# A change to a kernel

A Trainium2 kernel in Tile for eight cores. Each change is traced through the code before it is run; then its result is given, and at the end why.

## The inputs

From the reference program:

~~~python
D_MODEL = 2048
BATCH = 1
SEQ = 256
DEPTH = 1
A_HEAD_DIM = 128
A_WIDTH = D_MODEL // 2
A_HEADS = A_WIDTH // A_HEAD_DIM
A_CHUNK = 64
B_HEAD_DIM = 128
B_WIDTH = D_MODEL // 2
B_HEADS = B_WIDTH // B_HEAD_DIM
Q_BLOCK = 128
D_FF = -(-(8 * D_MODEL) // (3 * 256)) * 256
N_IN = 4 * A_WIDTH + 3 * B_WIDTH + B_HEADS + 2 * D_MODEL
RMS_EPS = 1e-6
CHUNK = 64
N_META = 16
D_RWKV = 1024
RWKV_HEAD = 64
N_RWKV_HEADS = D_RWKV // RWKV_HEAD
D_DECAY_LORA = 64
D_AAA_LORA = 64
D_CONV = 1024
CONV_GROUP = 64
CONV_WIDTH = 3
LNX_EPS = 64e-5
RW_COLS = 4 * D_RWKV + D_DECAY_LORA + D_AAA_LORA
CV_COLS = 4 * D_CONV
IN_COLS = RW_COLS + CV_COLS
D_MIX = D_RWKV + D_CONV
_drawn_inputs = setup_float32
def setup_float32(seed=0):
    out = dict(first_inputs(seed))
    for name, value in second_inputs(seed + 1).items():
        if name != "x":
            out[name + "_2"] = value
    return out
def setup_float32(seed=0):
    import zlib
    import numpy as np
    out = dict(_drawn_inputs(seed))
    spreads = {}
    factors = {'hgrn_norm_w': 4.455,
     'norm_mix_post': 2.983,
     'norm_ffn_pre': 3.057,
     'norm_ffn_post': 13.102,
     'w_lora_up_2': 5.448,
     'a0_2': 7.629,
     'k_k_2': 200.0,
     'k_a_2': 5.451,
     'lnx_g_2': 19.465,
     'lnx_b_2': 200.0,
     'b_fox_f': 5.033}
    for name, (base, spread) in spreads.items():
        noise = np.random.default_rng([zlib.crc32(name.encode()), seed]).standard_normal(out[name].shape)
        drawn = base * np.exp(spread * noise) if base else spread * noise
        out[name] = __import__('jax').numpy.asarray(drawn.astype(out[name].dtype))
    for name, factor in factors.items():
        out[name] = (out[name] * factor).astype(out[name].dtype)
    return out
def setup_inputs():
    return {k: jnp.asarray(v).astype(jnp.bfloat16) for k, v in setup_float32(0).items()}
~~~

## The kernel

This version passes the check below. Parts that the changes do not touch are left out, as marked.

~~~python
import numpy as np
import ml_dtypes
import concourse.bass as bass
from concourse import mybir
bf = mybir.dt.bfloat16
f32 = mybir.dt.float32
AF = mybir.ActivationFunctionType
OP = mybir.AluOpType
AX = mybir.AxisListType
G = [list(range(8))]
EPS = 1e-6
LNX_EPS = 64e-5
DEC = float(np.exp(-0.5))
def input_shard_spec():
    A = ("core_a", "core_b", "hbm")
    return {
        "w_up_a": (None, None, A),
        "w_up_b": (None, None, A),
        "w_o": (None, None, A),
        "w_ffn_down": (None, None, A),
        "w_out_2": (None, None, A),
        "b_fox_f": (None, A),
# ... lines 23 to 59 left out
def kernel(tc, ins, outs):
    nc = tc.nc
    V, S, T, PL, SY = nc.vector, nc.scalar, nc.tensor, nc.gpsimd, nc.sync
# ... lines 63 to 65 left out
    def act(out, in_, func, **kw):
        return S.activation(out, in_, func, **kw)
    def hold(dma, trig):
        tc.add_manual_dep(dma.ins, trig.ins.name, mybir.DependencyInfo(mybir.DependencyClass.Sync, mybir.DependencyReason.DATA), reason="load")
    def group(*dsts, stream=None):
        kw = {} if stream is None else dict(stream=stream)
        return tc.collective(replica_groups=G, shared_outs=list(dsts), sems=len(dsts), **kw)
    def send(cc, i, dst, src, to="S p R f"):
        n = cc.remote_dma_broadcast_einops(dst, src, remote_sem=cc.sems[i], repeat="R p f -> " + to)
        cc.wait_inc(cc.sems[i], n, acquire=[dst])
        return cc.last_trigger
    turn = [0]
    def exchange(dst, src):
        turn[0] ^= 1
        with group(dst, stream="ab"[turn[0]]) as cc:
            return send(cc, 0, dst, src)
    with tc.sbuf_pool(name="sb", bufs=1) as SB, tc.psum_pool(name="pp", bufs=1) as PP:
        R0, R1, R2 = 0, 45120, 45120 + 24576
        RT = R2 + 45056
        RM = RT + 4 * 8192 + 8704
        KO = RM + 28672
        cur = {}
        def at(name, shape, dt, off):
            return SB.tile(shape, dt, name=name, offset=off)
        def bump(region, name, shape, dt):
            sz = int(np.prod(shape[1:])) * (2 if dt == bf or dt == mybir.dt.int16 else 4)
            sz = (sz + 31) // 32 * 32
            base, lim = {"RM": (RM, KO), "KO": (KO, 212832), "B2": (R1, RT), "HG": (R2 + 32768, RT), "T1": (RM + 12288, KO), "B3": (RM, KO), "FB": (RT + 24576, RT + 32768)}[region]
            o = cur.get(region, base)
            assert o + sz <= lim, (name, region, o + sz - lim)
            cur[region] = o + sz
            return SB.tile(shape, dt, name=name, offset=o)
        ring = {"ps": (0, 1, 2, 3, 4), "pj": (5, 6, 7)}
        nxt = {}
        def bank(tag):
            if tag[0] == "b":
                return tag
            nxt[tag] = (nxt.get(tag, -1) + 1) % len(ring[tag])
            return "b%d" % ring[tag][nxt[tag]]
        def ps(name="ps", tag="ps"):
            return PP.tile([128, 512], f32, name=name, tag=bank(tag), bufs=1)
        def psb(name="psb", tag="ps"):
            return PP.tile([128, 1024], bf, name=name, tag=bank(tag), bufs=1)
# ... lines 109 to 119 left out
        cb = bump("KO", "cb", [128, 896], bf)
# ... lines 121 to 123 left out
        S.dma_start(out=ca[:], in_=c1_d[:])
        S.dma_start(out=cd[:], in_=c3_d[:])
# ... lines 126 to 131 left out
        def vec(name, src, n):
            nonlocal nrow
            (S if nrow < 51 else PL).dma_start(out=(prow1 if nrow < 51 else prow)[nrow : nrow + n, :], in_=src)
            rows[name] = nrow
            nrow += n
# ... lines 137 to 144 left out
        SY.dma_start_transpose(out=xT[:, 0:8, :], in_=ins["x"][0, :, 0:1024])
        SY.dma_start_transpose(out=xT[:, 8:16, :], in_=ins["x"][0, :, 1024:2048])
# ... lines 147 to 166 left out
        A_ORD = (1, 0, 2, 3)
        def load_a(j):
            SY.dma_start(out=wa[:, :, j, :], in_=kp(win[:, bass.ds(pid * 128 + A_ORD[j] * 1024, 128)]))
        def load_b(j):
            SY.dma_start(out=wb[:, :, j * 128 : j * 128 + 128], in_=kp(win[:, bass.ds(pid * 128 + 4096 + j * 1024, 128)]))
        load_a(0)
        SY.dma_start_transpose(out=xo[:], in_=ins["x"][0, :, bass.ds(pid * 256, 256)])
        SY.dma_start_transpose(out=mT[:], in_=ins["meta_tokens_2"][:, :])
# ... lines 175 to 182 left out
        SY.dma_start(out=wg[:, :, 0:256], in_=kp(win[:, bass.ds(pid * 256 + 7176, 256)]))
        SY.dma_start(out=wg[:, :, 256:512], in_=kp(win[:, bass.ds(pid * 256 + 9224, 256)]))
        SY.dma_start(out=wub[:], in_=kp(ins["w_up_b"][0]))
        SY.dma_start(out=wua[:], in_=kp(ins["w_up_a"][0]))
        SY.dma_start(out=w2l[:], in_=kp(ins["w_in_2"][0][:, 4096:4224]))
        wfi = ins["w_ffn_in"][0]
        def load_wf(c, trig, q):
            half, nk, width, off = q % 2, (8, 4)[c], (256, 448)[c], (0, 256)[c]
            k0 = q // 2 * nk
            src = wfi[k0 * 128 : (k0 + nk) * 128, bass.ds(pid * 704 + half * 5632 + off, width)]
            hold(SY.dma_start(out=wfc[c][:, k0 : k0 + nk, half * width : half * width + width], in_=kp(src)), trig)
        ra = bump("KO", "ra", [128, 5 * 128], bf)
        ke, be, ve = (bump("KO", n, [128, 320], bf) for n in ("ke", "be", "ve"))
# ... lines 196 to 205 left out
        def col(name, i=0):
            return (pv1 if rows[name] < 51 else pv)[:, rows[name] + i : rows[name] + i + 1]
        def rsq(out, in_, scale, eps, bias=0.0):
            t = bump_tmp(in_)
            act(t, in_, AF.Ln, scale=scale, bias=eps_ap(eps))
            act(out, t, AF.Exp, scale=-0.5, bias=bias if bias == 0.0 else eps_ap(bias))
        epst = {}
        def eps_ap(v):
            if v not in epst:
                t = bump("KO", "eps%d" % len(epst), [128, 1], f32)
                V.memset(t[:], v)
                epst[v] = t
            return epst[v][:]
        lnt = [bump("KO", "lnt%d" % i, [128, 272], f32) for i in range(2)]
        lni = [0]
        def bump_tmp(in_):
            lni[0] ^= 1
            return lnt[lni[0]][0 : in_.shape[0], 0 : in_.shape[-1]]
# ... lines 224 to 236 left out
        r0 = bump("KO", "r0", [128, 256], f32)
        rsq(r0[:], pS[:, 0:256], 1.0 / 2048, EPS)
        lb = bump("KO", "lb", [128, 3], f32)
        V.tensor_tensor(lb[:, 2:3], col("lb", 1), col("lb", 0), OP.subtract)
        act(lb[:, 2:3], lb[:, 2:3], AF.Exp)
        V.tensor_scalar(lb[:, 2:3], lb[:, 2:3], 1.0, None, OP.add)
        V.reciprocal(lb[:, 0:1], lb[:, 2:3])
        V.tensor_scalar(lb[:, 1:2], lb[:, 0:1], -1.0, 1.0, OP.mult, OP.add)
        def m(name, w=256, dt=f32, n=128):
            return bump("RM", name, [n, w], dt)
        def hg(name, w=256, dt=f32):
            return bump("HG", name, [128, w], dt)
        def proj(w_of, out, N=256, rhs=h):
            for kt in range(16):
                T.matmul(out, w_of(kt), rhs[:, kt, 0:N], start=kt == 0, stop=kt == 15)
        def sigm(out, z, w, L):
            act(L, z, AF.Exp, scale=-1.0)
            act(L, L, AF.Ln, bias=1.0)
            act(out, L, AF.Exp, scale=-1.0)
        pz = ps(tag="pj")
        proj(lambda kt: wa[:, kt, 0, :], pz[:, 0:256])
# ... lines 258 to 265 left out
        V.tensor_scalar(z[:], z[:], -40.0, None, OP.max)
        act(e_[:], z[:], AF.Exp, scale=-1.0)
        act(L[:], e_[:], AF.Ln, bias=1.0)
        act(e_[:], e_[:], AF.Ln, scale=lb[:, 0:1], bias=1.0)
        kk_, b = m("kh"), m("b")
        V.tensor_tensor(e_[:], e_[:], L[:], OP.subtract)
        V.tensor_tensor_scan(b[:], onesf[:], e_[:], 0.0, OP.mult, OP.add)
        V.tensor_tensor(z[:], z[:], L[:], OP.add)
        act(kk_[:], z[:], AF.Exp, scale=-1.0)
        oml = lb[:, 1:2]
        for kt in range(16):
# ... lines 277 to 285 left out
        for t in range(2):
            act(vf[:, t * 128 : t * 128 + 128], pvv[:, t * 256 : t * 256 + 128], AF.Copy, scale=r0c[:, t : t + 1])
            V.scalar_tensor_tensor(ls[:, t : t + 1], pvv[:, t * 256 + 128 : t * 256 + 129], r0c[:, t : t + 1], bfox[:], OP.mult, OP.add)
        lx = m("lx", 4)
        V.tensor_scalar(lx[:, 0:2], ls[:], 0.0, None, OP.min)
        V.scalar_tensor_tensor(lx[:, 2:4], lx[:, 0:2], 2.0, ls[:], OP.mult, OP.subtract)
        act(lx[:, 2:4], lx[:, 2:4], AF.Exp)
        act(lx[:, 2:4], lx[:, 2:4], AF.Ln, bias=1.0)
        V.tensor_tensor(ls[:], lx[:, 0:2], lx[:, 2:4], OP.subtract)
        U = m("U", 256)
        PL.memset(U[:], 1.0)
# ... lines 297 to 308 left out
        Kt, Qt = [], []
        for li, B in enumerate((128, 64, 32, 16)):
            n = 128 // B
            d = hg("d%d" % li)
            b3, d3 = blk(b[:], 2 * B), blk(d[:], 2 * B)
            V.tensor_tensor(d3, b3, b3[:, :, B - 1 : B].broadcast_to([128, n, 2 * B]), OP.subtract)
            act(d3[:, :, 0:B], d3[:, :, 0:B], AF.Exp, scale=-1.0)
            act(d3[:, :, B : 2 * B], d3[:, :, B : 2 * B], AF.Exp)
            kt_, qt_ = hg("kt%d" % li, 256, bf), hg("qt%d" % li, 256, bf)
            k3, q3 = blk(kt_[:], 2 * B), blk(qt_[:], 2 * B)
# ... lines 319 to 346 left out
        P = m("P", 384, bf)
        S.copy(P[:], pl[:, 0:384])
        d = hg("dd")
        d3, b3 = blk(d[:], 16), blk(b[:], 16)
        V.tensor_tensor(d3, b3, b3[:, :, 7:8].broadcast_to([128, 16, 16]), OP.subtract)
        V.tensor_scalar(d[:], d[:], 85.0, -85.0, OP.min, OP.max)
        eq, ek = hg("eq"), hg("ek")
        act(eq[:], d[:], AF.Exp)
        act(ek[:], d[:], AF.Exp, scale=-1.0)
        qd, kd = m("qd", 256, bf), m("kd", 256, bf)
        V.tensor_tensor(qd[:], eq[:], qh[:], OP.mult)
# ... lines 358 to 370 left out
        for t in range(2):
            act(vh[:, t * 128 : t * 128 + 128], pi_[:, t * 128 : t * 128 + 128], AF.Copy, scale=r0c[:, t : t + 1])
        po = ps()
        v0, v1 = vh[:, 0:128], vh[:, 128:256]
# ... lines 375 to 381 left out
        for t in range(2):
            sl_ = slice(t * 256, t * 256 + 256)
            V.tensor_tensor(sc[:, sl_], cm[:, sl_], pc[:, 0:256], OP.subtract)
            T.matmul(psc[:, sl_], qk[:, t * 128 : t * 128 + 128], qk[:, 256:512], start=True, stop=True)
            V.scalar_tensor_tensor(sc[:, sl_], psc[:, sl_], 128.0 ** -0.5, sc[:, sl_], OP.mult, OP.add)
            V.tensor_reduce(mx[:, t : t + 1], sc[:, sl_], AX.X, OP.max, negate=True)
            act(pe[:, sl_], sc[:, sl_], AF.Exp, bias=mx[:, t : t + 1], accum_out=mx[:, 2 + t : 3 + t])
            V.reciprocal(mx[:, 4 + t : 5 + t], mx[:, 2 + t : 3 + t])
            V.tensor_scalar(pe[:, sl_], pe[:, sl_], mx[:, 4 + t : 5 + t], None, OP.mult)
        ptp = psb()
        pairs = [(0, 0), (1, 0), (1, 1)]
        for i, (t, s) in enumerate(pairs):
            T.transpose(ptp[:, i * 128 : i * 128 + 128], pe[:, t * 256 + s * 128 : t * 256 + s * 128 + 128], ident)
        pT = m("pT", 384, bf)
# ... lines 396 to 400 left out
        ob = m("ob", 256, bf)
        S.copy(ob[:], pf[:, 0:256])
        eb = at("eb", [128, 2048], bf, RT + 24576)
        ea = at("ea", [128, 2048], bf, RT + 24576 + 4096)
        e8 = lambda t: t[:].rearrange("p (r f) -> p r f", r=8)
        trb = exchange(e8(eb), ob[:])
# ... lines 407 to 413 left out
        osq = m("osq", 256, bf)
        act(osq[:], po[:, 0:256], AF.Square)
        pr = ps()
        T.matmul(pr[:, 0:256], ones, osq[:], start=True, stop=True)
        rs = gz
        rsq(rs[:], pr[:, 0:256], 1.0 / 128, EPS)
        V.tensor_tensor(rs[:], rs[:], sl[:], OP.mult)
        oa = m("oa", 256, bf)
        V.tensor_tensor(oa[:], po[:, 0:256], rs[:], OP.mult)
        trg = exchange(e8(ea), oa[:])
        em = at("em", [128, 2, 8, 256], bf, RT)
        gx_ = group(em[:, 0], em[:, 1], stream="b")
        gcc = gx_.__enter__()
        hold(SY.dma_start(out=wo[:], in_=kp(ins["w_o"][0])), trb)
        for q in (0, 2):
            load_wf(0, trg, q)
# ... lines 430 to 437 left out
        rm = bump("RM", "rm", [128, 16], f32)
        rsq(rm[:], pm[:, 0:16], 1.0 / 2048, EPS)
        mh = bump("KO", "mh", [128, 16, 16], bf)
        V.tensor_tensor(mh[:], mT[:], rm[:].unsqueeze(1).broadcast_to([128, 16, 16]), OP.mult)
# ... lines 442 to 459 left out
        for j in range(2):
            js = slice(j * 256, j * 256 + 256)
            for r in range(8):
                T.matmul(pua[j][:, 0:256], wua[:, r, j * 128 : j * 128 + 128], e8(ea)[:, r, :], start=r == 0, stop=r == 7)
            V.tensor_tensor(sgt[0][:, js], sgt[0][:, js], pua[j][:, 0:256], OP.mult)
            V.tensor_tensor(mg[:, js], sgt[0][:, js], sgt[1][:, js], OP.add)
            trg = send(gcc, j, em[:, j], mg[:, js])
            if j == 0:
                load_wf(0, trg, 1)
# ... lines 469 to 474 left out
        def first_px(i):
            for kt in range(16):
                T.matmul(pxp[:, i * 256 : i * 256 + 256], wfc[0][:, kt, i * 256 : i * 256 + 128], xw2[:, kt, :], start=kt == 0, stop=kt == 15)
            S.copy(px0[:, i * 256 : i * 256 + 256], pxp[:, i * 256 : i * 256 + 256])
        first_px(0)
        def tail(pz, xo_, wpost, wnext_o, e_dst, rtag, TB, KB, before, mid):
# ... lines 481 to 484 left out
            if True:
                cc = tcc if rtag == "2" else cc1
                for j in range(2):
                    js = slice(j * 256, j * 256 + 256)
                    act(zs[:, js], pz[j][:, 0:256], AF.Copy, scale=wnext_o(j))
                    trz = send(cc, j, e_dst[:, j], zs[:, js])
                    if rtag == "1" and j == 1:
                        load_wf(1, trz, 1)
                    act(st[:, 0, js], pz[j][:, 0:256], AF.Square)
                    V.scalar_tensor_tensor(st[:, 1, js], pz[j][:, 0:256], col(wpost, j), xo_[:, js], OP.mult, OP.mult)
                    if j == 0:
                        V.tensor_scalar(zw[:, js], pz[j][:, 0:256], col(wpost, j), None, OP.mult)
                        V.tensor_tensor(st[:, 2, js], zw[:, js], zw[:, js], OP.mult)
                    else:
                        act(st[:, 2, js], pz[j][:, 0:256], AF.Square, scale=col(wpost, j))
                before()
                row = bump(TB, "row" + rtag, [1, 768], bf)
                prs = [ps(), ps(), ps()]
                for i in range(3):
                    for j in range(2):
                        T.matmul(prs[i][0:1, 0:256], ones[:, 0:1], st[:, i, j * 256 : j * 256 + 256], start=j == 0, stop=j == 1)
                S.copy(row[:, 0:256], prs[0][0:1, 0:256])
                V.tensor_copy(row[:, 256:512], prs[1][0:1, 0:256])
                S.copy(row[:, 512:768], prs[2][0:1, 0:256])
                trg = send(cc, 2, rows8[:], row[:], "S (R p) f")
                (tgx if rtag == "2" else cx1).__exit__(None, None, None)
            V.tensor_scalar(zw[:, 256:512], pz[1][:, 0:256], col(wpost, 1), None, OP.mult)
            mid(0)
# ... lines 513 to 516 left out
            r16_ = bump(KB, "rb" + rtag, [128, 256], bf)
            rsq(r16_[:], pa[:, 0:256], 1.0 / 2048, EPS)
            mid(1)
            return r16_, zw, trg, pb2
        def tail_rr(r16_, pb2, Sprev, rtag, KB):
            r = bump(KB, "r" + rtag, [128, 256], f32)
            S.copy(r[:], r16_[:])
            Sn = bump(KB, "S" + rtag, [128, 256], f32)
            V.tensor_tensor(Sn[:], r[:], pb2[:, 256:512], OP.mult)
            V.scalar_tensor_tensor(Sn[:], pb2[:, 0:256], 2.0, Sn[:], OP.mult, OP.add)
            V.tensor_tensor(Sn[:], Sn[:], r[:], OP.mult)
            V.tensor_tensor(Sn[:], Sn[:], Sprev[:], OP.add)
            rr = bump(KB, "rr" + rtag, [128, 256], f32)
            rsq(rr[:], Sn[:], 1.0 / 2048, EPS)
            return r, rr, Sn
        wn1 = bump("KO", "wn1", [128, 10], f32)
# ... lines 533 to 544 left out
        def ffn0(j, i):
            for r in range(8):
                T.matmul(pj0[:, i * 256 : i * 256 + 256], wfc[0][:, 2 * r + j, i * 256 : i * 256 + 128], ezw[:, j, r, :], start=i + j + r == 0, stop=j == 1 and r == 7, skip_group_check=True)
        def ffn0_part(part):
            for j, i in (((0, 0),), ((0, 1), (1, 0), (1, 1)))[part]:
                ffn0(j, i)
        rows8s = {"1": bump("T1", "rows81", [8, 768], bf)}
        cx1 = group(ezw[:, 0], ezw[:, 1], rows8s["1"][:], stream="c")
        cc1 = cx1.__enter__()
        r1b, zw1, trg, pst1 = tail(pzz, xof, "wmp", lambda j: wn1[:, j : j + 1], ezw, "1", "T1", "KO", lambda: first_px(1), ffn0_part)
        for q in (2, 4, 6, 3, 5, 7):
            load_wf(1, trg, q)
        trows = trg
        h2 = at("h2", [128, 16, 256], bf, RT + 32768)
        h2v = h2[:].rearrange("p (r j) t -> p j r t", j=2)
        xw2v = xw2[:].rearrange("p (r j) t -> p j r t", j=2)
        def bc(ap, n):
            return ap.unsqueeze(1).broadcast_to([128, n, 256])
        for e, j, q in ((PL, 1, 1), (V, 0, 0), (V, 0, 1), (V, 1, 0)):
            k = slice(4 * q, 4 * q + 4)
            e.tensor_tensor(h2v[:, j, k, :], ezw[:, j, k, :], bc(r1b[:], 4), OP.mult)
            e.tensor_tensor(h2v[:, j, k, :], h2v[:, j, k, :], xw2v[:, j, k, :], OP.add)
        r1, rr1, S1 = tail_rr(r1b, pst1, Sx, "1", "KO")
        x1o = bump("KO", "x1o", [128, 512], f32)
        for j in range(2):
            js = slice(j * 256, j * 256 + 256)
            V.tensor_tensor(x1o[:, js], zw1[:, js], r1[:], OP.mult)
        V.tensor_tensor(x1o[:], x1o[:], xof, OP.add)
# ... lines 573 to 575 left out
        def load_wd(rs, trig):
            for r in rs:
                hold(SY.dma_start(out=wd[:, r, :, :], in_=wdn[r * 704 : r * 704 + 640, :].rearrange("(j p) c -> p j c", p=128)), trig)
        w2i = at("w2i", [128, 16, 1152], bf, R0)
        wq = ins["w_in_2"][0]
        order = [4096, 1024, 0, 2048, 3072, 4224, 5248, 6272, 7296]
        wo2 = at("wo2", [128, 16, 256], bf, R0 + 36864)
        def load2(i, trig):
            src = wq[:, bass.ds(pid * 128 + order[i], 128)]
            hold(SY.dma_start(out=w2i[:, :, i * 128 : i * 128 + 128], in_=kp(src)), trig)
        ktord = [2 * r + j for j in range(2) for r in range(8)]
        def ffn_mm(out, w_of, rhs):
            for n, kt in enumerate(ktord):
                T.matmul(out, w_of(kt), rhs(kt), start=n == 0, stop=n == 15)
        load_wd(range(8), trows)
        hold(SY.dma_start(out=wd5[:], in_=wdn.rearrange("(r q) c -> q r c", q=704)[640:704]), trows)
        hold(SY.dma_start(out=wl[0:64, :], in_=ins["w_lora_up_2"][0]), trows)
        hold(SY.dma_start(out=wl[64:128, :], in_=ins["a_lora_up_2"][0]), trows)
        cur["RM"] = RM
        eact = [bump("RM", "eact%d" % j, [128 if j < 5 else 64, 8, 256], bf) for j in range(6)]
        gbuf = [bump("FB", "gb%d" % i, [128, 256], f32) for i in range(2)]
        ubuf = [bump("FB", "ub%d" % i, [128, 256], f32) for i in range(2)]
# ... lines 598 to 601 left out
        for j in range(6):
            pj = ps(tag="pj") if j else pj0
            n = 128 if j < 5 else 64
            g_, u_, a_ = gbuf[j % 2], ubuf[j % 2], abuf[j]
            c, o_ = (0, j * 128) if j < 2 else (1, j * 128 - 256)
            wc, n_ = wfc[c], (256, 448)[c]
            rhs = lambda kt: h2[:, kt, :]
            if j == 0:
                pass
            elif j < 5:
                ffn_mm(pj[:, 0:256], lambda kt: wc[:, kt, o_ : o_ + 128], rhs)
                ffn_mm(pj[:, 256:512], lambda kt: wc[:, kt, n_ + o_ : n_ + o_ + 128], rhs)
                pg_, pu_ = pj[:, 0:256], pj[:, 256:512]
            else:
                ffn_mm(pj[:, 0:256], lambda kt: wf5[:, kt, :], rhs)
                pg_, pu_ = pj[0:64, 0:256], pj[64:128, 0:256]
            if j == 0:
                for i in range(2):
                    sl_ = slice(i * 256, i * 256 + 256)
                    V.tensor_tensor(u_[:], pj[:, sl_], r1b[:], OP.mult)
                    V.tensor_tensor(px0[:, sl_], px0[:, sl_], u_[:], OP.add)
# ... lines 623 to 625 left out
            if j < 5:
                V.tensor_tensor(u_[0:n], pu_, rr1[0:n], OP.mult)
            else:
                S.copy(u_[0:64], pu_)
                V.tensor_tensor(u_[0:64], u_[0:64], rr1[0:64], OP.mult)
            V.tensor_tensor(a_[0:n], g_[0:n], u_[0:n], OP.mult)
            if j == 2:
                zg = bump("FB", "zg", [128, 512], bf)
                x1g = at("x1g", [128, 8, 2, 256], bf, RT)
                for i in range(2):
                    js = slice(i * 256, i * 256 + 256)
                    zi = V.tensor_scalar(zg[:, js], x1o[:, js], col("gino", i), None, OP.mult)
                    if i == 0:
                        tc.keep_in_program_order(zi)
                x1f = x1g[:].rearrange("p r j t -> p r (j t)")
                with group(x1f, stream="c") as cc:
                    send(cc, 0, x1f, zg[:])
            trg = exchange(eact[j][:], a_[0:n])
            if j == 5:
                load2(1, trg)
                ef = at("ef", [128, 2, 8, 256], bf, RT + 8192)
                rows8s["2"] = at("rows82", [8, 768], bf, R0 + 36864)
                tgx = group(ef[:, 0], ef[:, 1], rows8s["2"][:], stream="c")
                tcc = tgx.__enter__()
        tc.keep_in_program_order(S.preload_act_table_set("natural_log_exp_and_others"))
        pfd = [ps(), ps()]
        for j in range(6):
            for jo in range(2):
                for r in range(8):
                    w_ = wd[:, r, j, jo * 128 : jo * 128 + 128] if j < 5 else wd5[:, r, jo * 128 : jo * 128 + 128]
                    T.matmul(pfd[jo][:, 0:256], w_, eact[j][:, r, :], start=j + r == 0, stop=j == 5 and r == 7)
        def w(name, width=320, dt=f32, n=128):
            sz = width * (2 if dt == bf else 4) + 32
            return bump("B2" if cur.get("B2", R1) + sz <= RT else "B3", name, [n, width], dt)
        pxs, pz2 = [w("pxs%d" % i, 272) for i in range(2)], []
        pxp2 = [None, None]
        wc2 = lambda i, kt: w2i[:, kt, i * 128 : i * 128 + 128] if i else w2l[:, kt, :]
        def second_px(i, part):
            if part == 0:
                pxp2[i] = ps(tag="pj")
            p = pxp2[i]
            for kt in range(8 * part, 8 * part + 8):
                T.matmul(p[:, 16:272], wc2(i, kt), x1g[:, kt // 2, kt % 2, :], start=kt == 0, stop=False, skip_group_check=True)
            for kt in range(8 * part, 8 * part + 8):
                T.matmul(p[:, 0:16], wc2(i, kt), mh[:, kt, :], start=False, stop=kt == 15, skip_group_check=True)
            if part:
                S.copy(pxs[i][:], p[:, 0:272])
        def second_z(i, j):
            if j == 0:
                pz2.append(ps(tag="pj"))
            for r in range(8):
                T.matmul(pz2[i][:, 0:256], wc2(i, 2 * r + j), ef[:, j, r, :], start=j + r == 0, stop=j == 1 and r == 7)
        r2b, zw2, trg, pst2 = tail(pfd, x1o[:], "wfp", lambda j: wn1[:, 4 + j : 5 + j], ef, "2", "B2", "B2", lambda: second_px(0, 0), lambda j: second_px(0, 1) if j == 0 else (second_z(0, 0), second_z(0, 1)))
        for i in (2, 3):
            load2(i, trg)
        hold(SY.dma_start(out=cb[:], in_=c2_d[:]), trg)
        for i in (4, 6, 7, 8, 5):
            load2(i, trg)
        gf = w("gf", 256, bf)
        hold(SY.dma_start(out=gf[:], in_=ins["norm_f_g_2"][None, :].broadcast_to([128, 256])), trg)
        hold(SY.dma_start(out=wo2[:], in_=kp(ins["w_out_2"][0])), trg)
        second_px(1, 0)
        second_px(1, 1)
# ... lines 689 to 694 left out
        om = w("om", 5)
        for i, nm in enumerate(("mul", "muk", "mur", "muv", "mug")):
            V.tensor_scalar(om[:, i : i + 1], col(nm), -1.0, 1.0, OP.mult, OP.add)
        oka = w("oka", 1)
        V.tensor_scalar(oka[:], col("k_a"), -1.0, 1.0, OP.mult, OP.add)
        sw, sa = w("sw"), w("sa", 272)
        kx, rx, vx = w("kx"), w("rx"), w("vx")
        kkr, bb = w("kkr"), w("bb")
        for t in (sw, kx, rx, vx, kkr, bb):
            PL.memset(t[:, 0:48], 0.0)
        D = slice(48, 320)
        RL = slice(64, 320)
# ... lines 707 to 710 left out
        PL.memset(Ws3[:, :, 0:1], 1.0)
        h3 = at("h3", [128, 16, 272], bf, RT + 32768)
        h3v = h3[:].rearrange("p (r j) t -> p j r t", j=2)
        x1gv = x1g[:].rearrange("p r j t -> p j r t")
        def h3_mul(e, j, q):
            k = slice(4 * q, 4 * q + 4)
            return e.tensor_tensor(h3v[:, j, k, 16:272], ef[:, j, k, :], bc(r2b[:], 4), OP.mult)
        def h3_add(e, j, q):
            k = slice(4 * q, 4 * q + 4)
            return e.tensor_tensor(h3v[:, j, k, 16:272], h3v[:, j, k, 16:272], x1gv[:, j, k, :], OP.add)
        def h3_part(e, j, q):
            m_ = h3_mul(e, j, q)
            if e is PL:
                tc.keep_in_program_order(m_)
            h3_add(e, j, q)
# ... lines 726 to 734 left out
        V.tensor_tensor(S2[:], S2[:], S1[:], OP.add)
        rsq(R3[:, 16:272], S2[:], 1.0 / 2048, EPS)
        tz = [w("tz%d" % i, 256) for i in range(2)]
        def shift(nm, i, raw, out):
            V.tensor_scalar(out, raw[:, 1:273], om[:, i : i + 1], None, OP.mult)
            V.scalar_tensor_tensor(out, raw[:, 0:272], col("mu" + nm), out, OP.mult, OP.add)
        def both(i):
            V.tensor_tensor(tz[i][:], pz2[i][:, 0:256], r2b[:], OP.mult)
            V.tensor_tensor(pxs[i][:, 16:272], pxs[i][:, 16:272], tz[i][:], OP.add)
# ... lines 744 to 749 left out
        h3_mul(V, 0, 0)
        act(lo[0:64], lo[0:64], AF.Exp, scale=-2.0)
        act(lo[0:64], lo[0:64], AF.Ln, bias=1.0)
        act(lo[0:64], lo[0:64], AF.Exp, scale=-1.0)
        ring["ps"], ring["pj"] = (0, 2, 3, 4), (5, 6, 1)
        prv = [(ps(tag="pj"), 2), (ps(tag="pj"), 3)]
        qk_ = lambda j, q: ktord[8 * j + 4 * q : 8 * j + 4 * q + 4]
        def rv_mm(kts, which=(0, 1)):
            for p, i in [prv[x] for x in which]:
                for kt in kts:
                    T.matmul(p[:, 0:272], w2i[:, kt, i * 128 : i * 128 + 128], h3[:, kt, :], start=kt == 1, stop=kt == ktord[7])
# ... lines 761 to 769 left out
        V.tensor_tensor(pxs[1][:, 16:272], pxs[1][:, 16:272], tz[1][:], OP.add)
        V.tensor_tensor(raws["k"][:, 1:273], pxs[1][:], R3[:], OP.mult)
        act(sw[:, D], sw[:, D], AF.Exp, scale=-1.0)
        ksq = w("ksq", 272, bf)
        V.tensor_scalar(kx[:, D], raws["k"][:, 1:273], om[:, 1:2], None, OP.mult)
        V.tensor_scalar(sa[:], pwa[1][:, 0:272], col("a0"), -40.0, OP.add, OP.max)
        V.scalar_tensor_tensor(kx[:, D], raws["k"][:, 0:272], col("muk"), kx[:, D], OP.mult, OP.add)
        act(sw[:, D], sw[:, D], AF.Ln, bias=1.0)
        act(sw[:, D], sw[:, D], AF.Exp, scale=-1.0)
        act(ksq[:], kx[:, D], AF.Square, scale=col("k_k"))
        for i in range(6):
            T.matmul(pwa[0][:, 0:256], ones, ef[:, 0, i, :], start=True, stop=True)
        rv_mm(qk_(1, 1))
        pn = ps()
        T.matmul(pn[:, 0:272], bones, ksq[:], start=True, stop=True)
        rn, Wi, cw_ = w("rn", 272), w("Wi"), w("cw_")
        V.tensor_tensor_scan(cw_[:], rmask[:].rearrange("p c t -> p (c t)"), sw[:], 0.0, OP.mult, OP.add)
        act(sa[:], sa[:], AF.Exp, scale=-1.0)
        act(sa[:], sa[:], AF.Ln, bias=1.0)
        act(Wi[:], cw_[:], AF.Exp, scale=DEC)
        V.tensor_scalar(rn[:], pn[:, 0:272], 1e-24, None, OP.max)
        h3_add(V, 0, 0)
        h3_add(V, 0, 1)
        rsq(rn[:], rn[:], float(2.0**20), 0.0, bias=float(10 * np.log(2.0)))
        act(sa[:], sa[:], AF.Exp, scale=-1.0)
        act(Ws3[:, :, 1:65], cw_[:].rearrange("p (c t) -> p c t", c=5), AF.Exp, scale=-DEC)
        V.scalar_tensor_tensor(kkr[:, D], kx[:, D], col("k_k"), rn[:], OP.mult, OP.mult)
        V.tensor_tensor(bb[:, D], kkr[:, D], sa[:], OP.mult)
        ra3 = ra[:].rearrange("p (c t) -> p c t", c=5)
        c5 = lambda t: t[:].rearrange("p (c t) -> p c t", c=5)
        hh_ = lambda hh: slice(64 * hh, 64 * hh + 64)
        be3, ke3, ve3 = c5(be), c5(ke), c5(ve)
        V.tensor_tensor(be3, c5(bb), c5(Wi), OP.mult)
        V.tensor_tensor(ra3[:, :, 64:128], c5(kkr), Ws3[:, :, 0:64], OP.mult)
        rk, rkb = w("rk", 256), w("rkb", 256, bf)
        sgx, lg = w("sgx", 256), w("lg", 256)
        u, cv, Cs = w("u", 274), w("cv", 256), w("Cs", 272)
        PL.memset(u[:, 0:2], 0.0)
        cv1 = w("cv1", 256)
        gc, sc_ = w("gc", 256), w("sc_", 256)
        mb = w("mb", 256, bf)
        emb = at("emb", [128, 8, 256], bf, RT)
        ema = at("ema", [128, 8, 256], bf, RT + 4096)
        pt_ = lambda out, in_, c: PL.tensor_scalar(out, in_, c, 0.0, OP.mult, OP.add)
        gx = w("gx", 272)
        got = {}
        def do_r():
            shift("r", 2, raws["r"], rx[:, D])
            V.tensor_tensor(ra3[:, :, 0:64], c5(rx), Ws3[:, :, 1:65], OP.mult)
            PL.tensor_tensor(rk[:], rx[:, RL], kx[:, RL], OP.mult)
            pt_(rkb[:], rk[:], col("r_k"))
        def do_v():
            shift("v", 3, raws["v"], vx[:, D])
        def do_ve():
            S.copy(ve[:], vx[:])
        def do_g0():
            V.tensor_tensor(raws["g"][:, 1:273], got["g"][:, 0:272], R3[:], OP.mult)
        def do_g1():
            shift("g", 4, raws["g"], gx[:])
            PL.tensor_scalar(sgx[:], gx[:, 16:272], -40.0, 0.0, OP.max, OP.add)
        def do_g2():
            sigm(sgx[:], sgx[:], 256, sgx[:])
            PL.tensor_tensor(sgx[:], gx[:, 16:272], sgx[:], OP.mult)
            pt_(lg[:], sgx[:], col("lnx_g"))
        def do_C():
            V.tensor_tensor(Cs[:], got["C"][:, 0:272], R3[:], OP.mult)
            PL.tensor_tensor(Cs[:], Cs[:], R3[:], OP.mult)
        def do_H0():
            V.tensor_tensor(u[:, 2:274], got["H"][:, 0:272], Cs[:], OP.mult)
            act(cv[:], u[:, 16:272], AF.Copy, scale=col("cw", 0))
        def do_H1():
            V.scalar_tensor_tensor(cv[:], u[:, 17:273], col("cw", 1), cv[:], OP.mult, OP.add)
            V.scalar_tensor_tensor(cv[:], u[:, 18:274], col("cw", 2), cv[:], OP.mult, OP.add)
        def do_gc0():
            V.tensor_tensor(gc[:], got["gc"][:, 16:272], R3[:, 16:272], OP.mult)
            V.tensor_scalar(sc_[:], gc[:], -40.0, None, OP.max)
        def do_gc1():
            sigm(sc_[:], sc_[:], 256, sc_[:])
            V.tensor_tensor(gc[:], gc[:], R3[:, 16:272], OP.mult)
            V.tensor_tensor(gc[:], gc[:], cv[:], OP.mult)
        def do_B():
            V.tensor_tensor(cv[:], gc[:], sc_[:], OP.mult)
            V.tensor_tensor(mb[:], got["B"][:, 16:272], cv[:], OP.mult)
            send(mc, 0, emb[:], mb[:])
        def fillers():
            for i, nm in ((4, "g"), (6, "C"), (7, "H"), (8, "gc"), (5, "B")):
                p = ps(tag="pj")
                for n, kt in enumerate(ktord[8:16] + ktord[0:8]):
                    lo_ = 0 if nm in "gCH" else 16
                    T.matmul(p[:, lo_:272], w2i[:, kt, i * 128 : i * 128 + 128], h3[:, kt, lo_:272], start=n == 0, stop=n == 15)
                    if n == 15:
                        got[nm] = p
                    yield
        fl = fillers()
        def fill(n):
            for _ in range(n):
                next(fl, None)
        mcc = group(emb[:], ema[:], stream="a")
        mc = mcc.__enter__()
        fill(8)
# ... lines 870 to 872 left out
        def mmx(o, l, r, st=True, sp=True):
            for hh in range(2):
                hs = hh_(hh)
                T.matmul(o[hs], l[hs], r[hs], start=st, stop=sp, skip_group_check=True)
# ... lines 877 to 879 left out
        tt3, qb3, L3 = c5(tt), c5(qb), c5(Lb)
        id64, idp = cb[:, 768:832], cb[:, 768:896]
        groups = ((0, 3), (3, 2))
        x2 = lambda ap, n: ap.unsqueeze(1).broadcast_to([128, n, ap.shape[-1]])
# ... lines 884 to 893 left out
        for c0, cn in groups:
            p, cs = npt[c0], slice(c0, c0 + cn)
            V.tensor_tensor(tt3[:, cs, :], pv3(p, cn, 128), x2(cb[:, 192:320], cn), OP.mult)
            S.copy(L3[:, cs, :], pv3(p, cn, 128)[:, :, 64:128])
            V.tensor_tensor(tt3[:, cs, :], tt3[:, cs, :], x2(idp, cn), OP.add)
        V.tensor_tensor(raws["v"][:, 1:273], prv[1][0][:, 0:272], R3[:], OP.mult)
# ... lines 900 to 906 left out
        for j in range(2):
            js = slice(j * 256, j * 256 + 256)
            tc.keep_in_program_order(PL.tensor_tensor(zw2[:, js], zw2[:, js], r2b[:], OP.mult))
            PL.tensor_tensor(x2o[:, js], x1o[:, js], zw2[:, js], OP.add)
# ... lines 911 to 914 left out
        def scores(c0, cn):
            p = ps()
            for c in range(c0, c0 + cn):
                o = (c - c0) * 192
                mmx(p[:, o : o + 128], ke3[:, c, :], ra3[:, c, :])
                mmx(p[:, o + 128 : o + 192], be3[:, c, :], ra3[:, c, 0:64])
            V.tensor_tensor(sk3[:, c0 : c0 + cn, :], pv3(p, cn, 192), x2(cb[:, 0:192], cn), OP.mult)
        def tokens(c0, cn):
            pt = psb()
            for c in range(c0, c0 + cn):
                for i, src in enumerate((ke3[:, c, :], be3[:, c, :], ve3[:, c, :], ra3[:, c, 64:128])):
                    o = (c - c0) * 256 + i * 64
                    for hh in range(2):
                        hs = hh_(hh)
                        T.transpose(pt[hs, o : o + 64], src[hs], ident[hs, hs])
            src = pt[:, 0 : cn * 256].rearrange("p (c t) -> p c t", c=cn)
            (S.copy if cn == 2 else V.tensor_copy)(tk3[:, c0 : c0 + cn, 0:256], src)
        def values(c0, cn):
            p = ps()
            for c in range(c0, c0 + cn):
                mmx(p[:, (c - c0) * 64 : (c - c0) * 64 + 64], sk3[:, c, 64:128], tk3[:, c, 128:192])
            S.copy(tk3[:, c0 : c0 + cn, 256:320], pv3(p, cn, 64))
        def bonus():
            pbn = ps()
            T.matmul(pbn[:, 0:256], bones, rkb[:], start=True, stop=True)
            V.tensor_tensor(rk[:], pbn[:, 0:256], vx[:, RL], OP.mult)
            PL.tensor_scalar(rk[:], rk[:], 1.0, col("lnx_b"), OP.mult, OP.add)
            PL.tensor_tensor(rk[:], rk[:], sgx[:], OP.mult)
        extra = [(scores, (1, 2)), (scores, (3, 2)), (scores, (0, 1)), (tokens, (0, 3)), (tokens, (3, 2)), (values, (0, 5))]
        def more():
            if extra:
                f, g = extra.pop(0)
                f(*g)
        for lv in range(5):
            gs = groups if lv < 3 else ((1, 2), (3, 2))
            for c0, cn in gs:
                p = ps()
                for c in range(c0, c0 + cn):
                    mmx(p[:, (c - c0) * 64 : (c - c0) * 64 + 64], L3[:, c, :], tt3[:, c, 0:64])
                V.tensor_tensor(qb3[:, c0 : c0 + cn, :], pv3(p, cn, 64), x2(cb[:, 320 + lv * 64 : 384 + lv * 64], cn), OP.mult)
            if lv == 0:
                for c0, cn in groups:
                    for c in range(c0, c0 + cn):
                        mmx(pT_[c0][:, (c - c0) * 128 : (c - c0) * 128 + 128], id64, tt3[:, c, :], c == c0, False)
            (do_r, do_v, do_g1, lambda: None, do_H1)[lv]()
            fill(4)
            for c0, cn in gs:
                b0 = min(c0, 3 * (c0 // 3))
                p = pT_[b0]
                for c in range(c0, c0 + cn):
                    o = (c - b0) * 128
                    mmx(p[:, o : o + 64], tt3[:, c, 64:128], qb3[:, c, :], False, False)
                    if lv < 4:
                        mmx(p[:, o + 64 : o + 128], qb3[:, c, :], tt3[:, c, 64:128], False, True)
                e = 128 if lv < 4 else 64
                src = p[:, (c0 - b0) * 128 : (c0 - b0 + cn) * 128].rearrange("p (c t) -> p c t", c=cn)
                S.copy(tt3[:, c0 : c0 + cn, 0:e], src[:, :, 0:e])
            if lv == 0:
                do_g0()
            if lv == 1:
                do_ve()
                do_C()
                more()
            if lv == 2:
                more()
                more()
            if lv == 3:
                do_g2()
                do_H0()
                more()
                bonus()
            if lv < 4:
                fill(4)
        while extra:
            more()
        fill(4)
        ring["ps"] = (0, 2, 3, 4, 7)
        gu = w("gu", 5 * 128, bf)
        gu3 = c5(gu)
        for c0, cn in ((0, 3), (3, 2)):
            p = ps()
            for c in range(c0, c0 + cn):
                o = (c - c0) * 128
                mmx(p[:, o : o + 128], tt3[:, c, 0:64], tk3[:, c, 192:320])
            if c0 == 3:
                V.tensor_scalar(gu[:, 384:640], p[:, 0:256], -1.0, None, OP.mult)
            else:
                act(gu[:, 0:384], p[:, 0:384], AF.Copy, scale=-1.0)
        fill(4)
        do_gc0()
        AT, Rn = w("AT", 192, bf), w("Rn", 256, bf)
        pAT, pRn = ps(), ps()
        Se = [w("Se%d" % i, 64, bf) for i in range(5)]
        def state0(c):
            p = pS4[:, c * 64 : c * 64 + 64]
            mmx(p, tk3[:, c, 0:64], tk3[:, c, 128:192], c == 0, False)
            mmx(p, tk3[:, c, 64:128], gu3[:, c, 64:128], False, c == 0)
        pS4 = ps()
        state0(0)
        V.tensor_scalar(Se[1][:], pS4[:, 0:64], Wsh[:, 64:65], None, OP.mult)
        for c in range(1, 4):
            mmx(pAT[:, (c - 1) * 64 : c * 64], gu3[:, c, 0:64], tk3[:, c, 64:128])
        S.copy(AT[:], pAT[:, 0:192])
        for c in range(1, 5):
            mmx(pRn[:, (c - 1) * 64 : c * 64], gu3[:, c, 0:64], sk3[:, c, 128:192])
        S.copy(Rn[:], pRn[:, 0:256])
        do_gc1()
        fill(3)
        py = ps()
        for c in range(1, 4):
            state0(c)
        for c in range(1, 5):
            o = py[:, (c - 1) * 64 : c * 64]
            mmx(o, tk3[:, c, 128:192], sk3[:, c, 0:64], c == 1, False)
            mmx(o, gu3[:, c, 64:128], sk3[:, c, 128:192], False, False)
        for c in range(1, 5):
            if c < 4:
                p = pS4[:, c * 64 : c * 64 + 64]
                mmx(p, id64, Se[c][:], False, False)
                mmx(p, AT[:, (c - 1) * 64 : c * 64], Se[c][:], False, True)
                V.tensor_scalar(Se[c + 1][:], p, Wsh[:, c * 65 + 64 : c * 65 + 65], None, OP.mult)
            o = py[:, (c - 1) * 64 : c * 64]
            mmx(o, Se[c][:], ra3[:, c, 0:64], False, False)
            mmx(o, Se[c][:], Rn[:, (c - 1) * 64 : c * 64], False, c == 4)
            if c < 4:
                fill(2)
        yb, ys = w("yb", 256, bf), w("ys", 256, bf)
        V.tensor_copy(yb[:], py[:, 0:256])
        fill(4)
        pcen, pvr = ps(), ps()
        T.matmul(pcen[:, 0:256], cb[:, 640:768], yb[:], start=True, stop=True)
        act(ys[:], pcen[:, 0:256], AF.Square)
        pwarm = ps()
        fill(96)
        for i in range(0):
            T.matmul(pwarm[:, 0:272], ones, h3[:, i, :], start=True, stop=True)
        T.matmul(pvr[:, 0:256], bones, ys[:], start=True, stop=True)
        for i in range(6):
            T.matmul(pwarm[:, 0:272], ones, h3[:, i, :], start=True, stop=True)
        mn, vr = w("mn", 256), w("vr", 256)
        do_B()
        V.tensor_tensor(mn[:], pcen[:, 0:256], lg[:], OP.mult)
        rsq(vr[:], pvr[:, 0:256], 1.0 / 64, LNX_EPS)
        V.tensor_tensor(mn[:], mn[:], vr[:], OP.mult)
        ma = w("ma", 256, bf)
        V.tensor_tensor(ma[:], mn[:], rk[:], OP.add)
        me.__exit__(None, None, None)
        trg = send(mc, 1, ema[:], ma[:])
        mcc.__exit__(None, None, None)
        ms.__exit__(None, None, None)
        ring["ps"] = (0, 1, 2, 3, 4, 5, 6, 7)
        of = at("of", [128, 2, 8, 256], bf, RT + 16384)
        po2 = [ps(), ps()]
        ssq, tot, junk = w("ssq", 2), w("tot", 2), w("junk", 256)
        tsl = lambda t: slice(t * 128, t * 128 + 128)
        for t in range(2):
            o = po2[t][:, 0:256]
            for j in range(2):
                T.matmul(o[:, j * 128 : j * 128 + 128], x2o[:, j * 256 + t * 128 : j * 256 + t * 128 + 128], ident, start=j == 0, stop=False, skip_group_check=True)
            for r in range(8):
                T.matmul(o, emb[:, r, tsl(t)], wo2[:, 8 + r, :], start=False, stop=False, skip_group_check=True)
        efs = [at("efin%d" % t, [128, 8, 258], bf, RT + 8192 if t == 0 else RT + 24576) for t in range(2)]
        fcc = group(efs[0][:], efs[1][:], stream="b")
        fc = fcc.__enter__()
        for t in range(2):
            o = po2[t][:, 0:256]
            for r in range(8):
                T.matmul(o, ema[:, r, tsl(t)], wo2[:, r, :], start=False, stop=r == 7, skip_group_check=True)
            act(junk[:], o, AF.Square, accum_out=ssq[:, t : t + 1])
            fin = w("fin%d" % t, 258, bf)
            V.tensor_tensor(fin[:, 0:256], o, gf[:], OP.mult)
            V.tensor_copy(fin[:, 256:257], ssq[:, t : t + 1])
            V.tensor_tensor(fin[:, 257:258], ssq[:, t : t + 1], fin[:, 256:257], OP.subtract)
            send(fc, t, efs[t][:], fin[:])
        fcc.__exit__(None, None, None)
        for t in range(2):
            V.tensor_reduce(tot[:, t : t + 1], efs[t][:, :, 256:258], AX.XY, OP.add)
            rsq(tot[:, t : t + 1], tot[:, t : t + 1], 1.0 / 2048, EPS)
            V.tensor_scalar(of[:, t], efs[t][:, :, 0:256], tot[:, t : t + 1], None, OP.mult)
            SY.dma_start(out=outs[0][0, t * 128 : t * 128 + 128, :], in_=of[:, t].rearrange("p r f -> p (r f)"))
~~~

## The check

Each version is built for the chip and then run in the instruction-level simulator with its race detector on. The run must end, and the outputs must be finite and agree with the reference within bounds. A version can fail by a data race, a semaphore race, a deadlock, NaN or inf, wrong values, a read of memory that it has not written, or a refusal by the build. The simulator fills memory that was never written with NaN and refuses most reads of bytes that still belong to an earlier tile. Tile gives a tile its slot at its first write; tiles of one tag take their slots in the order in which the code first writes them, while other ready work may be reordered; a deadlock over slots is found when the kernel is built.

## Change 1, to the kernel above

~~~diff
--- before.py
+++ after.py
@@ -812,6 +812,7 @@
         ema = at("ema", [128, 8, 256], bf, RT + 4096)
         pt_ = lambda out, in_, c: PL.tensor_scalar(out, in_, c, 0.0, OP.mult, OP.add)
         gx = w("gx", 272)
+        vb = w("vb", 320, bf)
         got = {}
         def do_r():
             shift("r", 2, raws["r"], rx[:, D])
@@ -821,7 +822,7 @@
         def do_v():
             shift("v", 3, raws["v"], vx[:, D])
         def do_ve():
-            S.copy(ve[:], vx[:])
+            S.copy(vb[:], vx[:])
         def do_g0():
             V.tensor_tensor(raws["g"][:, 1:273], got["g"][:, 0:272], R3[:], OP.mult)
         def do_g1():
@@ -957,6 +958,9 @@
                     for c in range(c0, c0 + cn):
                         mmx(pT_[c0][:, (c - c0) * 128 : (c - c0) * 128 + 128], id64, tt3[:, c, :], c == c0, False)
             (do_r, do_v, do_g1, lambda: None, do_H1)[lv]()
+            if lv == 2:
+                pve = ps()
+                T.matmul(pve[:, 0:320], cb[:, 640:768], vb[:], start=True, stop=True)
             fill(4)
             for c0, cn in gs:
                 b0 = min(c0, 3 * (c0 // 3))
@@ -976,6 +980,7 @@
                 do_C()
                 more()
             if lv == 2:
+                S.copy(ve[:], pve[:, 0:320])
                 more()
                 more()
             if lv == 3:
@@ -1038,12 +1043,10 @@
             mmx(o, Se[c][:], Rn[:, (c - 1) * 64 : c * 64], False, c == 4)
             if c < 4:
                 fill(2)
-        yb, ys = w("yb", 256, bf), w("ys", 256, bf)
-        V.tensor_copy(yb[:], py[:, 0:256])
+        ys = w("ys", 256, bf)
+        act(ys[:], py[:, 0:256], AF.Square)
         fill(4)
-        pcen, pvr = ps(), ps()
-        T.matmul(pcen[:, 0:256], cb[:, 640:768], yb[:], start=True, stop=True)
-        act(ys[:], pcen[:, 0:256], AF.Square)
+        pvr = ps()
         pwarm = ps()
         fill(96)
         for i in range(0):
@@ -1053,7 +1056,7 @@
             T.matmul(pwarm[:, 0:272], ones, h3[:, i, :], start=True, stop=True)
         mn, vr = w("mn", 256), w("vr", 256)
         do_B()
-        V.tensor_tensor(mn[:], pcen[:, 0:256], lg[:], OP.mult)
+        V.tensor_tensor(mn[:], py[:, 0:256], lg[:], OP.mult)
         rsq(vr[:], pvr[:, 0:256], 1.0 / 64, LNX_EPS)
         V.tensor_tensor(mn[:], mn[:], vr[:], OP.mult)
         ma = w("ma", 256, bf)
@@ -1073,22 +1076,25 @@
                 T.matmul(o[:, j * 128 : j * 128 + 128], x2o[:, j * 256 + t * 128 : j * 256 + t * 128 + 128], ident, start=j == 0, stop=False, skip_group_check=True)
             for r in range(8):
                 T.matmul(o, emb[:, r, tsl(t)], wo2[:, 8 + r, :], start=False, stop=False, skip_group_check=True)
-        efs = [at("efin%d" % t, [128, 8, 258], bf, RT + 8192 if t == 0 else RT + 24576) for t in range(2)]
-        fcc = group(efs[0][:], efs[1][:], stream="b")
+        efs = [at("efin%d" % t, [128, 8, 129], f32, RT + 8192 if t == 0 else RT + 24576) for t in range(2)]
+        hv = [slice(0, 64), slice(64, 128)]
+        fcc = group(*[efs[t][p] for t in range(2) for p in hv], stream="b")
         fc = fcc.__enter__()
         for t in range(2):
             o = po2[t][:, 0:256]
             for r in range(8):
                 T.matmul(o, ema[:, r, tsl(t)], wo2[:, r, :], start=False, stop=r == 7, skip_group_check=True)
-            act(junk[:], o, AF.Square, accum_out=ssq[:, t : t + 1])
-            fin = w("fin%d" % t, 258, bf)
-            V.tensor_tensor(fin[:, 0:256], o, gf[:], OP.mult)
-            V.tensor_copy(fin[:, 256:257], ssq[:, t : t + 1])
-            V.tensor_tensor(fin[:, 257:258], ssq[:, t : t + 1], fin[:, 256:257], OP.subtract)
-            send(fc, t, efs[t][:], fin[:])
+            fin = w("fin%d" % t, 129)
+            act(junk[:], o, AF.Square, accum_out=fin[:, 128:129])
+            V.tensor_tensor(fin[:, 0:128].bitcast(bf), o, gf[:], OP.mult)
+            for i, p in enumerate(hv):
+                send(fc, 2 * t + i, efs[t][p], fin[p])
         fcc.__exit__(None, None, None)
         for t in range(2):
-            V.tensor_reduce(tot[:, t : t + 1], efs[t][:, :, 256:258], AX.XY, OP.add)
-            rsq(tot[:, t : t + 1], tot[:, t : t + 1], 1.0 / 2048, EPS)
-            V.tensor_scalar(of[:, t], efs[t][:, :, 0:256], tot[:, t : t + 1], None, OP.mult)
-            SY.dma_start(out=outs[0][0, t * 128 : t * 128 + 128, :], in_=of[:, t].rearrange("p r f -> p (r f)"))
+            for i, p in enumerate(hv):
+                c = tot[p, t : t + 1]
+                V.tensor_reduce(c, efs[t][p, :, 128:129], AX.XY, OP.add)
+                act(lnt[i][p, 0:1], c, AF.Ln, scale=1.0 / 2048, bias=eps_ap(EPS)[p])
+                act(c, lnt[i][p, 0:1], AF.Exp, scale=-0.5)
+                V.tensor_scalar(of[p, t], efs[t][p, :, 0:128].bitcast(bf), c, None, OP.mult)
+                SY.dma_start(out=outs[0][0, t * 128 + 64 * i : t * 128 + 64 * i + 64, :], in_=of[p, t].rearrange("p r f -> p (r f)"))
~~~

### Trace

1. Hunks in the diff's order.
- `vb = w("vb", 320, bf)`: new SBUF tile, 640 bytes.
- `do_ve`: its ScalarE copy now writes `vb` instead of `ve`.
- At `lv == 2`, `pve = ps()` (one more ring call) and a 320-column matmul of `cb[:, 640:768]` with `vb`.
- Later at `lv == 2`, `S.copy(ve[:], pve[:, 0:320])`.
- `yb`, `pcen` and the old centring matmul go; `ys` squares `py`.
- `mn` reads `py`.
- The finish: `efs` becomes f32 `[128, 8, 129]`, one group has four outputs, `fin` is f32 with bf16 bits in its first 128 words and the sum in word 128, and there are four half-partition sends.
- The last loop runs over two partition halves; `rsq` is written out with `lnt[i][p, 0:1]`.

2. Who writes `vb` before the matmul? `do_v` runs at `lv == 1` and writes `vx[:, D]`, columns 48 to 319. Columns 0 to 47 come from `PL.memset(t[:, 0:48], 0.0)`, whose list contains `vx`. `do_ve` at the end of `lv == 1` copies all 320 columns to `vb`. The matmul stands in `lv == 2`. All 320 columns are written, under this name, first. `cb` is loaded by `hold(SY.dma_start(out=cb[:], in_=c2_d[:]), trg)` much earlier.

3. Who reads `ve` before its new write? Its printed reader is `tokens`, through `ve3[:, c, :]`. The `extra` list pops `scores(1,2)` at lv 1, `scores(3,2)` and `scores(0,1)` at lv 2, and `tokens(0,3)` at lv 3. `scores` touches only `ke3`, `be3` and `ra3`. The copy into `ve` precedes both pops of lv 2, so `tokens` at lv 3 sees centred values. `bonus` reads `vx`, which stays uncentred, as the bonus needs.

4. Is the algebra the same? The old code formed C·y, with y in `py`, value dimension on partitions. Every term of `py` carries v linearly on the partition side:
- `tk3[:, c, 128:192]` is the transposed `ve`.
- `gu3[:, c, 64:128]` comes from `tk3[:, c, 256:320]`, which `values` forms as a time mix of `tk3[:, c, 128:192]`.
- `Se` comes from `state0` and identity or `AT` products, mixing key dimensions only.

The value dimension is never mixed, so applying the same `lhsT` to v instead of y gives the same result, whatever scale or orientation those 128 columns of `cb` hold. The zero columns stay zero. Rounding moves: v is rounded before and after centring, while the rounding of y into `yb` disappears. Both are bf16 steps, and the variance now comes from the f32 `py` itself. No large cancellation is added after the rounding, because the mean is removed from v before the recurrence.

5. Can `pve` close a slot cycle? Ring "ps" was last printed as `(0, 2, 3, 4)`; the makers of `pT_` and `npt`, and any ring change there, are left out. At `lv == 2` the two group tiles `p` are taken and each is read by its `V.tensor_tensor` before `pve`. Between the first write of `pve` and its `S.copy` only `fill(4)` (ring "pj") and matmuls into `pT_` occur; no `ps()` call lies between. The next one is in `more()`, after the copy. Whichever ring bank it gets, the previous holder's reads come earlier in the code. A `pT_` on the printed four-bank ring would already have met the many calls of levels 0 to 4, so one step of rotation does not change that question.

6. Does the rotation hurt the later long-lived banks? With the five-bank ring the calls are two `p`, `pAT`, `pRn`, `pS4`, `py`, `pvr`, `pwarm`. If the first takes position k, `pS4` takes k+4, `py` takes k again (the first `p`, already copied into `gu`), `pvr` k+1 and `pwarm` k+2. `pAT`'s copy into `AT` precedes `pwarm`. `pS4` and `py` are not overwritten by these. The eight-bank ring for `po2` starts after `mn` has read `py`, so even a coinciding bank waits for readers earlier in the code. `do_B` likewise reads its "pj" bank before `po2`.

7. `py` has two readers now: ScalarE for `ys`, VectorE for `mn`. Two engines reading one bank at once would collide, as the Trainium skill's PSUM page states. Tile serialises same-bank pairs of different engines within a tensor, and the `ys` square also feeds `pvr`, then `vr`. The final matmul into `py` carries `c == 4` as stop and precedes both. `mn` takes one PSUM input, `lg` being SBUF: legal.

8. Shapes of the finish. `efs` holds 8·129·4 = 4128 bytes, equal to the old 8·258·2. It spans RT+8192 to RT+12320 and RT+24576 to RT+28704; `of` begins at RT+16384 and takes 8192 bytes, ending where the second begins. No overlap. `fin` is 516 bytes as before. In w-space `vb` adds 640 and `yb` frees 512; growth is 128 bytes.

9. `fin`: ScalarE writes column 128 through `accum_out`, f32. VectorE writes `fin[:, 0:128].bitcast(bf)`, 256 bf16 elements, matching `o` and `gf`. Together they cover all 129 words before the sends. Could the f32 view of packed bf16 be NaN? The upper half of each word is a finite bf16, so its exponent field is not all ones.

10. Semaphores: `sems=len(dsts)` gives four; indices `2 * t + i` run 0, 1, 2, 3, each used once, each with its own `wait_inc` acquiring its own half. The DMA page of the Trainium skill asks for one semaphore per in-flight slot, which this keeps, one for each half. `efs[t][p]` is `[64, 8, 129]` and `fin[p]` `[64, 129]`, fitting "R p f -> S p R f". Partition stays dim 0; starts are 0 and 64.

11. Last loop, t=0,i=0: reduce `[64, 8, 1]` over XY into `tot[0:64, 0:1]`, f32. Ln with `eps_ap(EPS)[p]`, already memset, into `lnt[0][0:64, 0:1]`; Exp back into `c`; the bitcast view is `[64, 8, 256]`, as is `of[p, t]`. Output rows 0 to 63. t=0,i=1 gives rows 64 to 127; t=1,i=1 uses `lnt[1][64:128]` and rows 192 to 255. All operands of each instruction start on the same partition. Reuse of `lnt` across t is ordinary tile tracking. The old high/low split of the sum is replaced by the exact f32 word, so reducing one column is right. `ssq` is left allocated but unread.

12. Weighing: no printed line yields a fault. The riskiest new access is the `pve` bank inside the level loop, closed by `S.copy(ve[:], pve[:, 0:320])` standing before the next `ps()` call. What remains open is how the builder treats the strided bitcast and half-tile shared outputs; the printed lines agree in shape and bytes. The forecast is a pass.

Verdict before the run: it passes the check (chance of passing: 78 in 100).

### Result

The version passed the check.

## Why change 1 passed

A near version produced NaN or inf:

~~~text
concourse.bass_interp.WorkerFailure: Worker process crashed during simulation: 1 (exit code 1), 2 (exit code 1), 3 (exit code 1), 4 (exit code 1), 5 (exit code 1), 6 (exit code 1), 8 (exit code 1)
Worker 1 raised bass_rust.NonfiniteError: fin0_2213 has 1 nan elements, 0.006056201550387597%
(The other workers' errors are in this exception's `raised`, and on stderr.)
~~~

From that version to this one:

~~~diff
--- before.py
+++ after.py
@@ -1077,5 +1077,5 @@
             for r in range(8):
                 T.matmul(o, emb[:, r, tsl(t)], wo2[:, 8 + r, :], start=False, stop=False, skip_group_check=True)
-        efs = [at("efin%d" % t, [128, 8, 258], bf, RT + 8192 if t == 0 else RT + 24576) for t in range(2)]
+        efs = [at("efin%d" % t, [128, 8, 129], f32, RT + 8192 if t == 0 else RT + 24576) for t in range(2)]
         hv = [slice(0, 64), slice(64, 128)]
         fcc = group(*[efs[t][p] for t in range(2) for p in hv], stream="b")
@@ -1085,7 +1085,7 @@
             for r in range(8):
                 T.matmul(o, ema[:, r, tsl(t)], wo2[:, r, :], start=False, stop=r == 7, skip_group_check=True)
-            fin = w("fin%d" % t, 258, bf)
-            act(junk[:], o, AF.Square, accum_out=fin[:, 256:258].bitcast(f32))
-            V.tensor_tensor(fin[:, 0:256], o, gf[:], OP.mult)
+            fin = w("fin%d" % t, 129)
+            act(junk[:], o, AF.Square, accum_out=fin[:, 128:129])
+            V.tensor_tensor(fin[:, 0:128].bitcast(bf), o, gf[:], OP.mult)
             for i, p in enumerate(hv):
                 send(fc, 2 * t + i, efs[t][p], fin[p])
@@ -1094,7 +1094,7 @@
             for i, p in enumerate(hv):
                 c = tot[p, t : t + 1]
-                V.tensor_reduce(c, efs[t][p, :, 256:258].bitcast(f32), AX.XY, OP.add)
+                V.tensor_reduce(c, efs[t][p, :, 128:129], AX.XY, OP.add)
                 act(lnt[i][p, 0:1], c, AF.Ln, scale=1.0 / 2048, bias=eps_ap(EPS)[p])
                 act(c, lnt[i][p, 0:1], AF.Exp, scale=-0.5)
-                V.tensor_scalar(of[p, t], efs[t][p, :, 0:256], c, None, OP.mult)
+                V.tensor_scalar(of[p, t], efs[t][p, :, 0:128].bitcast(bf), c, None, OP.mult)
                 SY.dma_start(out=outs[0][0, t * 128 + 64 * i : t * 128 + 64 * i + 64, :], in_=of[p, t].rearrange("p r f -> p (r f)"))
~~~

The place most easily broken is the finish, where one tile mixes bf16 values with an f32 sum. In the near version `fin` is bf16, 258 wide, and `accum_out=fin[:, 256:258].bitcast(f32)` lays a 32-bit sum over two bf16 elements. The low half of a finite f32 holds arbitrary mantissa bits; read as bf16 it can have an all-ones exponent and a nonzero mantissa, a NaN.

The message counts 1 NaN at 0.006056201550387597%, that is 1 in 16512 = 64·258, the size of one `fin[p]` half in bf16. So the check on the bf16 view of a send is the likely point; the message names `fin0_2213`, not the instruction.

In the passing version `fin = w("fin%d" % t, 129)` is f32. Column 128 is a real f32, and each of the first 128 words takes its exponent from the upper bf16 of its pair. That bf16 is finite, so the word is finite. `efs` is f32 too; the sender writes the bf16 values, and the receiver reads them, through `bitcast(bf)`. The deciding rule, that finiteness is tested in the dtype of the view through which an operand is read, which for the send's uncast `fin[p]` is the tile's own dtype, is not stated by the message; it agrees with the message's element count and with the two runs, which differ only in the tiles' dtype and its casts. The bit layout is arithmetic. Whether a chip would mind the near version is not run; plain DMA copies move bits.

The trace in hindsight. The forecast was right. Step 9 decided it: it asks whether packed words can be NaN and closes on the finite upper half.

Step 3 says "`scores` touches only `ke3`, `be3` and `ra3`"; it also reads `cb` and writes `sk3`. None of that is `ve`, so its finding stands.

Step 5 says "only `fill(4)` (ring "pj") and matmuls into `pT_` occur"; the two `S.copy(tt3...)` also lie between. No call on ring "ps" does; `fill` can call only `ps(tag="pj")`.

Step 4's "whatever scale or orientation" rests on unseen contents of `cb`: moving the centring ahead of the recurrence needs it block-diagonal per 64-partition head. Step 5 on `pT_` rests on left-out lines. The pass settles both, and the half-tile bitcast, for the simulator.

To carry over. When a change packs values of two dtypes into one tile that is sent, check that every element is finite in the dtype of each view through which it is read, which for a send without a bitcast is the tile's declared dtype: bf16 pairs seen as f32 are finite if the upper one is, while an f32 seen as two bf16 can give NaN in its low half.
